# A change to a kernel

A Trainium2 kernel in Tile. Each change is traced through the code before it is run; then its result is given, and at the end why.

## The inputs

From the reference program:

~~~python
D_MODEL = 1024
BATCH = 1
SEQ = 1024
DEPTH = 2
DEC_BATCH = 8
DEC_SEQ = 8
PAST_LEN = 2048
PAGE_SIZE = 128
HEAD_DIM = 64
N_HEADS = 8
N_KV_HEADS = 2
GQA_GROUP = N_HEADS // N_KV_HEADS
D_ATTN = N_HEADS * HEAD_DIM
D_KV = N_KV_HEADS * HEAD_DIM
WINDOW = 128
BLOCK = 128
D_CONV = D_MODEL // 2
CONV_WIDTH = 31
POOL_WINDOWS = (2, 4, 8, 16)
N_POOL_GROUPS = len(POOL_WINDOWS)
POOL_GROUP_DIM = D_MODEL // N_POOL_GROUPS
POOL_BUF = max(POOL_WINDOWS) - 1
D_FF = -(-(8 * D_MODEL) // (3 * 256)) * 256
N_EVEN = (DEPTH + 1) // 2
N_ODD = DEPTH // 2
D_IN_EVEN = 2 * D_CONV + D_ATTN + 2 * D_KV
RMS_EPS = 1e-6
LN_EPS = 1e-5
NEG_INF = -1e30
kernel_name = 'hybrid_conv_swa_pool_decoder_step'
_drawn_inputs = setup_inputs
def setup_inputs(seed: int = 0) -> dict:
    key = jax.random.key(seed)
    ks = jax.random.split(key, 24)
    f32 = jnp.float32
    def nrm(k, shape, scale):
        return jax.random.normal(k, shape, f32) * scale
    win_buf = min(WINDOW, PAST_LEN)
    return {
        'x_prompt': nrm(ks[0], (BATCH, SEQ, D_MODEL), 1.0),
        'x_sample': nrm(ks[1], (DEC_BATCH, DEC_SEQ, D_MODEL), 1.0),
        'cache_conv': nrm(ks[2], (N_EVEN, DEC_BATCH, CONV_WIDTH - 1, D_CONV), 0.5),
        'cache_k': nrm(ks[3], (N_EVEN, DEC_BATCH, win_buf, N_KV_HEADS, HEAD_DIM), 1.0),
        'cache_v': nrm(ks[4], (N_EVEN, DEC_BATCH, win_buf, N_KV_HEADS, HEAD_DIM), 1.0),
        'state_pool': nrm(ks[5], (N_ODD, DEC_BATCH, POOL_BUF, D_MODEL), 1.0),
        'norm_mix': 1.0 + nrm(ks[6], (DEPTH, D_MODEL), 0.02),
        'norm_ffn': 1.0 + nrm(ks[7], (DEPTH, D_MODEL), 0.02),
        'w_in': nrm(ks[8], (N_EVEN, D_MODEL, D_IN_EVEN), D_MODEL ** -0.5),
        'q_norm': 1.0 + nrm(ks[9], (N_EVEN, HEAD_DIM), 0.02),
        'k_norm': 1.0 + nrm(ks[10], (N_EVEN, HEAD_DIM), 0.02),
        'sinks': nrm(ks[11], (N_EVEN, N_HEADS), 0.5),
        'w_dw': nrm(ks[12], (N_EVEN, CONV_WIDTH, D_CONV), CONV_WIDTH ** -0.5),
        'b_dw': nrm(ks[13], (N_EVEN, D_CONV), 0.02),
        'conv_norm_g': 1.0 + nrm(ks[14], (N_EVEN, D_CONV), 0.02),
        'conv_norm_b': nrm(ks[15], (N_EVEN, D_CONV), 0.02),
        'w_out': nrm(ks[16], (N_EVEN, D_CONV + D_ATTN, D_MODEL), (D_CONV + D_ATTN) ** -0.5),
        'w_pool': nrm(ks[17], (N_ODD, N_POOL_GROUPS, POOL_GROUP_DIM, POOL_GROUP_DIM), POOL_GROUP_DIM ** -0.5),
        'pool_scale': 1.0 + nrm(ks[18], (N_ODD, D_MODEL), 0.02),
        'w_gate': nrm(ks[19], (DEPTH, D_MODEL, D_FF), D_MODEL ** -0.5),
        'w_up': nrm(ks[20], (DEPTH, D_MODEL, D_FF), D_MODEL ** -0.5),
        'w_down': nrm(ks[21], (DEPTH, D_FF, D_MODEL), D_FF ** -0.5),
    }
def setup_inputs(seed=0):
    import zlib
    import numpy as np
    out = dict(_drawn_inputs(seed))
    spreads = {}
    factors = {'norm_ffn': 3.126,
     'q_norm': 25.55,
     'sinks': 165.458,
     'b_dw': 3.269,
     'conv_norm_g': 5.577,
     'conv_norm_b': 6.514,
     'pool_scale': 73.244}
    for name, (base, spread) in spreads.items():
        noise = np.random.default_rng([zlib.crc32(name.encode()), seed]).standard_normal(out[name].shape)
        drawn = base * np.exp(spread * noise) if base else spread * noise
        out[name] = __import__('jax').numpy.asarray(drawn.astype(out[name].dtype))
    for name, factor in factors.items():
        out[name] = (out[name] * factor).astype(out[name].dtype)
    return out
~~~

## The kernel

This version passes the check below.

~~~python
from collections import deque
from contextlib import ExitStack
import numpy as np
import concourse.bass as bass
import concourse.tile as tile
from concourse import mybir
from concourse.masks import make_identity
F32 = mybir.dt.float32
F32R = mybir.dt.float32r
BF16 = mybir.dt.bfloat16
AF = mybir.ActivationFunctionType
ALU = mybir.AluOpType
PSUM = bass.MemoryType.PSUM
P = 128
D = 1024
KT = D // P
SEQ = 1024
DEC = 8
NS = DEC * DEC
FF = 2816
FT = FF // P
CW = 31
HALO = CW - 1
CT = 4
HD = 64
NH = 8
WIN = 128
PB = 15
RMS_EPS = 1e-6
LN_EPS = 1e-5
NEG = -1e30
C0 = (0, 384, 768)
CWID = (384, 384, 320)
NC = 3
PC = (384, 384, 256)
HALF = (slice(0, 64), slice(64, 128))
IN_FIRST = ['a0', 'g0', 'k', 'a1', 'g1', 'v', 'q0', 'q1', 'q2', 'q3']
IN_FILL = ['a2', 'g2', 'a3', 'g3']
NB = 2
APART = (0, 3)
HEAD = (0, 2)
TAIL = (2, 0)
PRE = (False, True, True)
SS_PE = (False, True, True)
LATE = (False, False, False)
SQ_EARLY = (True, False, False)
EXTS_LATE = False
NT = 6
LAG = 4000.0
NORM_DVE = 0
CONV_LOW = 3000
POOL_LOW = 300
PRM = {}
def _prm_layout():
    at = 0
    for name, n in (('norm_mix', 2 * KT), ('norm_ffn', 2 * KT), ('pool_scale', KT), ('w_dw', CT * CW), ('b_dw', CT),
                    ('cn_g', CT), ('cn_b', CT), ('qg', 1), ('kg', 1), ('sinks', NH), ('sink_rows', 1), ('rcnt', 4 * 16)):
        PRM[name] = at
        at += n
    return at
NPRM = _prm_layout()
def _plan(layer):
    def mid(f):
        return [(n, layer, j) for j in range(f, f + NB) for n in ('gate', 'up')] + [('down', layer, j) for j in range(f, f + NB)]
    def apart(f, n):
        u, before = [], []
        for i in list(range(n)) * NC:
            g = f + i * NB
            gu = [(m, layer, j) for j in range(g, g + NB) for m in ('gate', 'up')]
            u += gu[:2] + before + gu[2:]
            before = [('down', layer, j) for j in range(g, g + NB)]
        return u + before
    h, t = HEAD[layer], TAIL[layer]
    u = apart(0, h) if h else []
    last = FT - t * NB
    for f in range(h * NB, last, NB):
        u += mid(f)
    if t:
        u += apart(last, t)
    return u
def _units():
    u = [('in', n) for n in IN_FIRST + IN_FILL]
    u += [('out', k) for k in range(KT)]
    return u + _plan(0) + [('pool', 0), ('pool', 1)] + _plan(1)
UNITS = _units()
def r32(ap):
    return ap.bitcast(F32)
class Paced:
    def __init__(self, engine, rate, fixed):
        self.engine, self.rate, self.fixed, self.t = engine, rate, fixed, 0.0
    def __getattr__(self, name):
        f = getattr(self.engine, name)
        def call(*a, **k):
            if name in ('matmul', 'transpose'):
                src = k.get('rhs', k.get('in_'))
                n = 1
                for d in (src.shape[1:] if name == 'matmul' else [P]):
                    n *= d
                self.t += n / 2.4 * (1 if src.dtype == F32R else 4) + 3
            else:
                n = 1
                for d in (k['out'] if 'out' in k else a[0]).shape[1:]:
                    n *= d
                self.t += n * self.rate + self.fixed
            return f(*a, **k)
        return call
class Weights:
    def __init__(self, nc, w_ap, raw_pool):
        self.nc, self.w, self.raw = nc, w_ap, raw_pool
        self.slots, self.kept = deque(), []
        self.loaded, self.next, self.ahead = deque(), 0, 1
    def add_pool(self, pool, n, name):
        self.slots.extend((pool, f"{name}{i}") for i in range(n))
    def load(self, convert=True):
        nc = self.nc
        if self.next >= len(UNITS):
            return
        slot = self.slots.popleft()
        pool, nm = slot
        raw = self.raw.tile([P, 1024], F32, tag="raw", name="raw")
        hi = pool.tile([P, 1024], F32R, tag=nm + "h", name="whi")
        lo = pool.tile([P, 1024], F32R, tag=nm + "l", name="wlo")
        nc.sync.dma_start(out=raw, in_=self.w[self.next])
        unit = UNITS[self.next]
        scale = 0.5 if unit[0] == 'in' and unit[1][0] == 'a' else 1.0
        if unit[0] != 'pool':
            self.slots.append(slot)
        else:
            self.kept.append(slot)
        self.loaded.append((hi, lo))
        self.next += 1
        def conv():
            self.S.activation(hi, raw, AF.Copy, scale=scale)
            if scale == 1.0:
                self.V.tensor_tensor(lo, raw, r32(hi), ALU.subtract)
            else:
                self.V.scalar_tensor_tensor(lo, raw, scale, r32(hi), ALU.mult, ALU.subtract)
        if not convert:
            return conv
        conv()
    def release(self):
        self.slots.extend(self.kept)
        self.kept = []
    def take(self, n):
        while len(self.loaded) < n + self.ahead and self.next < len(UNITS):
            self.load()
        return [self.loaded.popleft() for _ in range(n)]
class Act:
    def __init__(self, pool, c):
        w = CWID[c]
        self.hi, self.lo = [None, None], [None, None]
        for h in range(2):
            self.hi[h] = pool.tile([P, 4, w], F32R, tag=f"xh{c}{h}", name=f"xh{c}{h}")
            self.lo[h] = pool.tile([P, 4, w], F32R, tag=f"xl{c}{h}", name=f"xl{c}{h}")
    def __call__(self, kt):
        return self.hi[kt // 4][:, kt % 4, :], self.lo[kt // 4][:, kt % 4, :]
def body(tc, I, O):
    with ExitStack() as ctx:
        ctx.enter_context(tc.manual_schedule(engines={mybir.EngineType.PE}))
        _body(ctx, tc, I, O)
def _body(ctx, tc, I, O):
    nc = tc.nc
    V, S, T, G = Paced(nc.vector, 1.04, 65), Paced(nc.scalar, 0.85, 190), Paced(nc.tensor, 0, 0), nc.gpsimd
    cp = ctx.enter_context(tc.tile_pool(name="const", bufs=1))
    xp = ctx.enter_context(tc.tile_pool(name="xp", bufs=1))
    tp = ctx.enter_context(tc.tile_pool(name="tp", bufs=1))
    wraw = ctx.enter_context(tc.tile_pool(name="wraw", bufs=2))
    wa = ctx.enter_context(tc.tile_pool(name="wa", bufs=1))
    ps = ctx.enter_context(tc.tile_pool(name="ps", bufs=7, space=PSUM))
    st = ctx.enter_context(tc.tile_pool(name="st", bufs=1, space=PSUM))
    W = Weights(nc, I['w'], wraw)
    W.V, W.S = V, S
    W.add_pool(wa, 3, "wa")
    prm = cp.tile([P, NPRM], F32, name="prm")
    def pcol(name, i=0, n=1):
        return prm[:, PRM[name] + i:PRM[name] + i + n]
    def tmp():
        return tp.tile([P, 384], F32, tag="t", bufs=NT, name="t")
    def small(n):
        return tp.tile([P, 8], F32, tag="sm", bufs=8, name="sm")[:, :n]
    def bank():
        return ps.tile([P, 512], F32, tag="ps", name="ps")
    def sbank():
        return st.tile([P, 512], F32, tag="st", name="st")
    later, bg = [], deque()
    def flush():
        todo, later[:] = list(later), []
        for f in todo:
            f()
        pump()
    def pump(slack=0.0):
        while bg and V.t < T.t + slack:
            bg.popleft()()
        V.t = max(V.t, T.t - LAG)
    def low(n):
        return tc.high_priority(offset=-n)
    def mm3(out, pairs):
        n = len(pairs)
        for i, ((wh, wl), (xh, xl)) in enumerate(pairs):
            T.matmul(out=out, lhsT=wh, rhs=xh, start=i == 0, stop=False)
            T.matmul(out=out, lhsT=wh, rhs=xl, start=False, stop=False)
            T.matmul(out=out, lhsT=wl, rhs=xh, start=False, stop=i == n - 1)
        flush()
    def wcol(u, k):
        cs = slice(k * P, (k + 1) * P)
        return u[0][:, cs], u[1][:, cs]
    def split(dst, src):
        S.activation(dst[0], src, AF.Copy)
        V.tensor_tensor(dst[1], src, r32(dst[0]), ALU.subtract)
    def split_scaled(dst, src, g):
        S.activation(dst[0], src, AF.Identity, scale=g)
        V.scalar_tensor_tensor(dst[1], src, g, r32(dst[0]), ALU.mult, ALU.subtract)
    def rsqrt_of(r, p, w, e, then=None):
        r0 = tp.tile([P, 384], F32, tag="r0", bufs=1, name="r0")[:, :w]
        ev = (RMS_EPS, LN_EPS)[e]
        S.activation(r0, p, AF.Abs_reciprocal_sqrt, scale=-2.0, bias=eps[:, e:e + 1])
        S.activation(r, r0, AF.Square)
        def newton():
            V.scalar_tensor_tensor(r, p, -0.5 * ev, r, ALU.add, ALU.mult)
            V.scalar_tensor_tensor(r, r, 1.5, r0, ALU.add, ALU.mult)
            if then is not None:
                then()
        later.append(newton)
    class Norm:
        def __init__(self, c):
            self.c, self.w, self.n = c, CWID[c], 0
        def feed(self, src):
            if self.n == 0:
                self.sum = tp.tile([P, 384], F32, tag="ss", bufs=1, name="ss")[:, :self.w]
                S.activation(self.sum, src, AF.Square)
            else:
                q = tmp()[:, :self.w]
                S.activation(q, src, AF.Square)
                V.tensor_tensor(self.sum, self.sum, q, ALU.add)
            self.n += 1
        def on_pe(self, src):
            b = bank()[:, :self.w]
            for kt in range(KT):
                q = tmp()[:, :self.w]
                S.activation(q, src[:, kt, :], AF.Square)
                T.matmul(out=b, lhsT=ones_d, rhs=q, start=kt == 0, stop=kt == KT - 1)
            self.rs = tp.tile([P, 384], F32, tag=f"rs{self.c}", bufs=1, name="rs")[:, :self.w]
            rsqrt_of(self.rs, b, self.w, 0)
        def finish(self, then=None):
            self.rs = tp.tile([P, 384], F32, tag=f"rs{self.c}", bufs=1, name="rs")[:, :self.w]
            b = sbank()[:, :self.w]
            T.matmul(out=b, lhsT=ones_d, rhs=self.sum, start=True, stop=True)
            rsqrt_of(self.rs, b, self.w, 0, then)
    conv = tc.tile_pool(name="conv", bufs=1, side="right")
    cvp = conv.__enter__()
    acc = [cvp.tile([P, SEQ + NS], F32, tag=f"acc{i}", name=f"acc{i}") for i in range(CT)]
    convx = tc.tile_pool(name="convx", bufs=2, side="right")
    cxp = convx.__enter__()
    X = [Act(xp, c) for c in range(NC)]
    norms = [None] * NC
    Y = [None] * NC
    kv_pool = tc.tile_pool(name="kv", bufs=1)
    kvp = kv_pool.__enter__()
    kz = kvp.tile([P, 2, SEQ + NS], F32, name="kz")
    v_tok = kvp.tile([P, 9, P], F32, name="v_tok")
    x0_pool = tc.tile_pool(name="x0", bufs=1)
    x0p = x0_pool.__enter__()
    ones_d = cp.tile([P, P], F32, name="ones_d")
    V.memset(ones_d, -0.5 / D)
    eps = cp.tile([P, 2], F32, name="eps")
    V.memset(eps[:, 0:1], RMS_EPS)
    V.memset(eps[:, 1:2], LN_EPS)
    ones_h = cp.tile([P, P], F32, name="ones_h")
    V.memset(ones_h, 0.0)
    V.memset(ones_h[0:HD, 0:HD], -0.5 / HD)
    V.memset(ones_h[HD:P, HD:P], -0.5 / HD)
    ident = cp.tile([P, P], F32, name="ident")
    make_identity(nc, ident)
    ones_v = cp.tile([P, P], F32, name="ones_v")
    V.memset(ones_v, -0.5 / 512)
    x0, w0 = [], []
    for c in range(NC):
        x0.append(x0p.tile([P, KT, CWID[c]], F32, tag=f"x0{c}", name=f"x0{c}"))
        for k in range(0, KT, 2):
            nc.sync.dma_start(out=x0[c][:, k:k + 2, :], in_=I[f'x{c}'][:, k:k + 2, :])
            if c == 0 and k == 0:
                G.dma_start(out=prm, in_=I['prm'])
            if c == 0 and k in (0, 4, 6):
                w0.append(W.load(False))
    G.memset(kz[HD:P, 0, :], 0.0)
    G.memset(kz[0:HD, 1, :], 0.0)
    for kt in range(KT):
        if kt in (1, 4):
            w0.pop(0)()
        split_scaled(X[0](kt), x0[0][:, kt, :], pcol('norm_mix', kt))
    def squares(c):
        norms[c] = Norm(c)
        if not SS_PE[c]:
            for kt in range(KT):
                norms[c].feed(x0[c][:, kt, :])
    def measure(c):
        def scale():
            for kt in range(KT):
                V.tensor_tensor(x0[c][:, kt, :], x0[c][:, kt, :], norms[c].rs, ALU.mult)
                split_scaled(X[c](kt), x0[c][:, kt, :], pcol('norm_mix', kt))
        if SS_PE[c]:
            norms[c].on_pe(x0[c])
        else:
            norms[c].finish()
        if PRE[c]:
            later.append(scale)
    def scaled(b, c):
        if PRE[c]:
            return b
        t = tmp()[:, :CWID[c]]
        V.tensor_tensor(t, b, norms[c].rs, ALU.mult)
        return t
    V.tensor_scalar(pcol('qg'), pcol('qg'), HD ** -0.5, None, ALU.mult)
    def conv_taps(ct, e, es, t0, t1, then=None):
        s = acc[ct][:, SEQ:].rearrange("p (b t) -> p b t", b=DEC)
        left[ct] += CW
        def tap(k):
            left[ct] -= 1
            wk = pcol('w_dw', ct * CW + k)
            todo = [(acc[ct][:, t0:t1], e[:, t0 + k:t1 + k])]
            if t1 == SEQ:
                todo.append((s, es[:, :, k:k + DEC]))
            for dst, src in todo:
                if k == 0:
                    V.tensor_scalar(dst, src, wk, pcol('b_dw', ct), ALU.mult, ALU.add)
                else:
                    V.scalar_tensor_tensor(dst, src, wk, dst, ALU.mult, ALU.add)
        for k in range(CW):
            bg.append(lambda k=k: tap(k))
        if then is not None:
            bg.append(then)
    ln_done = [False] * NC
    left = [0] * CT
    def take_y(c):
        if Y[c] is None:
            Y[c] = Act(xp, c)
    def ln_start(c):
        w = CWID[c]
        cs = slice(C0[c], C0[c] + w)
        mb = bank()[:, :w]
        for ct in range(CT):
            T.matmul(out=mb, lhsT=ones_v, rhs=acc[ct][:, cs], start=ct == 0, stop=ct == CT - 1)
        def center():
            sqs = []
            for ct in range(CT):
                V.scalar_tensor_tensor(acc[ct][:, cs], mb, 2.0, acc[ct][:, cs], ALU.mult, ALU.add)
                sq = tmp()[:, :w]
                S.activation(sq, acc[ct][:, cs], AF.Square)
                sqs.append(sq)
            later.append(lambda: var(sqs))
        def var(sqs):
            vb = bank()[:, :w]
            for ct in range(CT):
                T.matmul(out=vb, lhsT=ones_v, rhs=sqs[ct], start=ct == 0, stop=ct == CT - 1)
            r = tp.tile([P, 384], F32, tag="r", bufs=1, name="r")[:, :w]
            rsqrt_of(r, vb, w, 1, lambda: out(r))
        def out(r):
            ts = []
            take_y(c)
            for ct in range(CT):
                t = tmp()[:, :w]
                V.tensor_tensor(t, acc[ct][:, cs], r, ALU.mult)
                S.activation(t, t, AF.Silu, scale=pcol('cn_g', ct), bias=pcol('cn_b', ct))
                ts.append(t)
            for ct in range(CT):
                split(Y[c](4 + ct), ts[ct])
            ln_done[c] = True
        later.append(center)
    def project(u, c):
        b = bank()[:, :CWID[c]]
        mm3(b, [(wcol(u, k), X[c](k)) for k in range(KT)])
        return b
    class Glu:
        def __init__(self, ct):
            self.ct = ct
            while ct > 1 and left[ct - 2]:
                if bg:
                    bg.popleft()()
                else:
                    flush()
            self.e = cxp.tile([P, HALO + SEQ], F32, tag="ext", bufs=2, name="ext")
            self.es = cxp.tile([P, DEC, HALO + DEC], F32, tag="exts", bufs=2, name="exts")
            V.memset(self.e[:, 0:HALO], 0.0)
            G.dma_start(out=self.es[:, :, 0:HALO], in_=I['cconv'][:, ct])
            self.u = W.take(2)
        def a(self, c):
            self.b = project(self.u[0], c)
        def g(self, c):
            b, bg_ = self.b, project(self.u[1], c)
            if self.ct == 0 and c == 0:
                measure(0)
            later.append(lambda: self.out(c, b, bg_))
        def out(self, c, b, bg_):
            e, es, w = self.e, self.es, CWID[c]
            th = tmp()[:, :w]
            S.activation(th, scaled(bg_, c), AF.Tanh, scale=0.5)
            ar = scaled(b, c)
            pump(1300.0)
            V.scalar_tensor_tensor(e[:, HALO + C0[c]:HALO + C0[c] + PC[c]], th[:, :PC[c]], 1.0, ar[:, :PC[c]], ALU.add, ALU.mult)
            if c == 2:
                V.scalar_tensor_tensor(es[:, :, HALO:], th[:, 256:320].rearrange("p (b t) -> p b t", b=DEC), 1.0,
                                       ar[:, 256:320].rearrange("p (b t) -> p b t", b=DEC), ALU.add, ALU.mult)
            if self.ct in APART:
                conv_taps(self.ct, e, es, C0[c], C0[c] + PC[c],
                          (lambda: later.append(lambda: ln_start(c))) if self.ct == 3 else None)
            elif c == 2:
                conv_taps(self.ct, e, es, 0, SEQ)
            if c == 2:
                G.dma_start(out=O['conv_p'][:, self.ct], in_=e[:, SEQ:])
                G.dma_start(out=O['conv_s'][:, self.ct], in_=es[:, :, DEC:])
    def head_norm(b, c, dsts, g):
        w = CWID[c]
        us, sq = scaled(b, c), tmp()[:, :w]
        S.activation(sq, us, AF.Square)
        def fin():
            m = sbank()[:, :w]
            T.matmul(out=m, lhsT=ones_h, rhs=sq, start=True, stop=True)
            r = tp.tile([P, 384], F32, tag="r", bufs=1, name="r")[:, :w]
            def out():
                for rows, dst in dsts:
                    V.scalar_tensor_tensor(dst, us[rows], g[rows], r[rows], ALU.mult, ALU.mult)
            rsqrt_of(r, m, w, 0, out)
        later.append(fin)
    def values(b, c):
        w = CWID[c]
        if PRE[c]:
            vt = tmp()[:, :w]
            S.activation(vt, b, AF.Copy)
        else:
            vt = scaled(b, c)
        if c == 2:
            G.dma_start(out=O['v_p'], in_=vt[:, 128:256])
            G.dma_start(out=O['v_s'], in_=vt[:, 256:320])
        def fin():
            tb = bank()
            nf = PC[c] // P
            for j in range(nf):
                T.transpose(out=tb[:, j * P:(j + 1) * P], in_=vt[:, j * P:(j + 1) * P], identity=ident)
            S.activation(v_tok[:, 3 * c:3 * c + nf, :], tb[:, :nf * P].rearrange("p (j d) -> p j d", d=P), AF.Copy)
            if c == 2:
                tb = bank()
                T.transpose(out=tb[0:NS, 0:P], in_=vt[:, 256:320], identity=ident)
                S.activation(v_tok[0:NS, 8, :], tb[0:NS, 0:P], AF.Copy)
        later.append(fin)
    def heads(name, u, c):
        b = project(u, c)
        w, o = CWID[c], C0[c]
        if name == 'k':
            head_norm(b, c, [(HALF[kv], kz[HALF[kv], kv, o:o + w]) for kv in range(2)], pcol('kg'))
        elif name == 'v':
            values(b, c)
        else:
            head_norm(b, c, [(slice(0, P), q_sb[:, int(name[1]), o:o + w])], pcol('qg'))
    gl = Glu(0)
    u, = W.take(1)
    for c in range(NC):
        gl.a(c)
        if c == 0:
            squares(0)
        if c + 1 < NC and SQ_EARLY[c + 1]:
            squares(c + 1)
        gl.g(c)
        if c + 1 < NC and not SQ_EARLY[c + 1]:
            squares(c + 1)
        if c + 1 < NC and not LATE[c + 1]:
            measure(c + 1)
        if c == 0:
            w0.pop(0)()
        heads('k', u, c)
        if c + 1 < NC and LATE[c + 1]:
            measure(c + 1)
            flush()
    flush()
    x0_pool.__exit__(None, None, None)
    att = tc.tile_pool(name="att", bufs=1)
    ap = att.__enter__()
    q_sb = ap.tile([P, 4, SEQ + NS], F32, name="q_sb")
    bias = ap.tile([P, NH, 2 * P], BF16, name="bias")
    bias_s = ap.tile([P, 4, 192], BF16, name="bias_s")
    for i in range(2):
        bt = ap.tile([P, 4, 256], F32, tag="P", bufs=2, name="P")
        nc.sync.dma_start(out=bt, in_=I['bias'][:, 4 * i:4 * i + 4])
        S.activation(bias[:, 4 * i:4 * i + 4], bt, AF.Copy)
    bt = ap.tile([P, 4, 256], F32, tag="P", bufs=2, name="P")
    nc.sync.dma_start(out=bt[:, :, :192], in_=I['bias_s'])
    S.activation(bias_s, bt[:, :, :192], AF.Copy)
    qbd = ap.tile([P, DEC, 2, 32], F32, name="qbd")
    G.memset(qbd, 0.0)
    for name in IN_FIRST[3:]:
        if name[0] == 'a':
            gl = Glu(int(name[1]))
            for c in range(NC):
                gl.a(c)
                gl.g(c)
        elif name[0] != 'g':
            u, = W.take(1)
            for c in range(NC):
                heads(name, u, c)
    fill = deque()
    for ct in (2, 3):
        gl = []
        def open_glu(ct=ct, gl=gl):
            gl.append(Glu(ct))
        for c in range(NC):
            def fa(c=c, gl=gl, open_glu=open_glu):
                if not gl:
                    open_glu()
                gl[0].a(c)
            fill.append(fa)
            fill.append(lambda c=c, gl=gl: gl[0].g(c))
    def filler():
        if fill:
            fill.popleft()()
        else:
            flush()
    G.dma_start(out=O['k_old'], in_=I['ck_nat'])
    G.dma_start(out=O['v_old'], in_=I['cv_nat'])
    ck = ap.tile([P, DEC, P], F32, tag="P", bufs=2, name="P")
    nc.sync.dma_start(out=ck, in_=I['ck'])
    cv = ap.tile([P, DEC, P], F32, tag="PT", bufs=2, name="PT")
    nc.sync.dma_start(out=cv, in_=I['cv'])
    filler()
    filler()
    k_new = ap.tile([P, P], F32, name="k_new")
    for kv, rows in enumerate(HALF):
        G.dma_start(out=O['k_p'][rows], in_=kz[rows, kv, SEQ - P:SEQ])
        G.dma_start(out=O['k_s'][rows], in_=kz[rows, kv, SEQ:])
        S.activation(k_new[rows, 0:NS], kz[rows, kv, SEQ:], AF.Copy)
        S.activation(k_new[rows, NS:], kz[rows, kv, 0:P - NS], AF.Copy)
    def softmax(pt, m, sink, n, w):
        es_, den = small(4), small(4)
        V.tensor_scalar(m, m, -1.0, None, ALU.mult)
        V.tensor_tensor(es_, m, sink, ALU.add)
        for g in range(n):
            S.activation(pt[:, g, :w], pt[:, g, :w], AF.Exp, bias=m[:, g:g + 1], accum_out=den[:, g:g + 1])
        S.activation(es_, es_, AF.Exp)
        def over():
            V.tensor_tensor(den, den, es_, ALU.add)
            V.reciprocal(den, den)
            for g in range(n):
                if g < NORM_DVE:
                    V.tensor_scalar(pt[:, g, :w], pt[:, g, :w], den[:, g:g + 1], None, ALU.mult)
                else:
                    S.activation(pt[:, g, :w], pt[:, g, :w], AF.Identity, scale=den[:, g:g + 1])
        later.append(over)
    for kv in range(2):
        rows = slice(kv * HD, kv * HD + HD)
        V.tensor_copy(qbd[rows, :, kv, :].rearrange("p b (g t) -> p b g t", g=4),
                      q_sb[rows, :, SEQ:].rearrange("p g (b t) -> p b g t", b=DEC))
    p_s = ap.tile([P, 4, 192], F32, tag="P", bufs=2, name="P")
    m_s = small(4)
    for t in range(4):
        b = bank()
        for bb in range(2):
            T.matmul(out=b[bb * 64:bb * 64 + 64, 0:P], lhsT=qbd[:, 2 * t + bb].rearrange("p v r -> p (v r)"),
                     rhs=ck[:, 2 * t + bb, :], start=True, stop=True)
        T.matmul(out=b[:, P:2 * P], lhsT=qbd[:, 2 * t:2 * t + 2].rearrange("p b v r -> p (b v r)"), rhs=k_new,
                 start=True, stop=True)
        V.tensor_tensor_reduce(out=p_s[:, t, 0:192], in0=b[:, 0:192], in1=bias_s[:, t, :], scale=1.0, scalar=pcol('sink_rows'),
                               op0=ALU.add, op1=ALU.max, accum_out=m_s[:, t:t + 1])
    softmax(p_s, m_s, pcol('sink_rows').broadcast_to([P, 4]), 4, 192)
    filler()
    pts = ap.tile([P, 2, 512], F32, tag="PT", bufs=2, name="PT")
    tb, tb2 = bank(), bank()
    for t in range(4):
        T.transpose(out=tb[:, t * P:(t + 1) * P], in_=p_s[:, t, 0:P], identity=ident)
        T.transpose(out=tb2[0:NS, t * P:(t + 1) * P], in_=p_s[:, t, P:192], identity=ident)
    S.activation(pts[:, 0, :], tb, AF.Copy)
    V.tensor_copy(pts[0:NS, 1, :], tb2[0:NS, :])
    def sample_out():
        av = bank()
        for b in range(DEC):
            T.matmul(out=av[:, b * 64:b * 64 + 64], lhsT=cv[:, b, :], rhs=pts[:, 0, b * 64:b * 64 + 64], start=b == 0,
                     stop=False, skip_group_check=True)
        T.matmul(out=av, lhsT=v_tok[0:NS, 8, :], rhs=pts[0:NS, 1, :], start=False, stop=True, skip_group_check=True)
        for kv in range(2):
            rows = slice(kv * HD, kv * HD + HD)
            src = av[rows, :].rearrange("p (b v g t) -> p v g b t", b=DEC, v=2, g=4)[:, kv]
            dst = q_sb[rows, :, SEQ:].rearrange("p g (b t) -> p g b t", b=DEC)
            for g in range(4):
                S.activation(dst[:, g], src[:, g], AF.Copy)
    steps = [(n, gp) for n in range(8) for gp in range(2)]
    probs, pts_of, avs = {}, {}, {}
    def scores(i):
        n, gp = steps[i]
        nk = P if n == 0 else 2 * P
        pt = probs[i] = ap.tile([P, 4, 256], F32, tag="P", bufs=2, name="P")
        m = small(4)
        for gi in range(2):
            g = 2 * gp + gi
            b = bank().rearrange("p (v k) -> p v k", v=2)
            T.matmul(out=b[:, :, :nk], lhsT=q_sb[:, g, n * P:(n + 1) * P], rhs=kz[:, :, (n + 1) * P - nk:(n + 1) * P],
                     start=True, stop=True)
            for kv in range(2):
                V.tensor_tensor_reduce(out=pt[:, 2 * gi + kv, :nk], in0=b[:, kv, :nk], in1=bias[:, 2 * g + kv, 256 - nk:],
                                       scale=1.0, scalar=pcol('sinks', 2 * g + kv), op0=ALU.add, op1=ALU.max,
                                       accum_out=m[:, 2 * gi + kv:2 * gi + kv + 1])
        softmax(pt, m, pcol('sinks', gp * 4, 4), 4, nk)
    def turn(i):
        n, gp = steps[i]
        pt = probs.pop(i)
        ptt = pts_of[i] = ap.tile([P, 2, 2, 2, P], F32, tag="PT", bufs=2, name="PT")
        for j in range(1 if n == 0 else 2):
            tb = bank()
            for x in range(4):
                T.transpose(out=tb[:, x * P:(x + 1) * P], in_=pt[:, x, j * P:(j + 1) * P], identity=ident)
            S.activation(ptt[:, j], tb.rearrange("p (g v q) -> p v g q", g=2, v=2), AF.Copy)
    def values_out(i):
        n, gp = steps[i]
        nh = 1 if n == 0 else 2
        if gp == 0:
            avs[n] = bank()
        ptt, av = pts_of.pop(i), avs[n]
        for j in range(nh):
            for kv, rows in enumerate(HALF):
                T.matmul(out=av[rows, gp * 256:gp * 256 + 256], lhsT=v_tok[:, n + 1 - nh + j, rows],
                         rhs=ptt[:, j, kv].rearrange("p g q -> p (g q)"), start=j == 0, stop=j == nh - 1,
                         skip_group_check=True)
        if gp == 1:
            S.activation(q_sb[:, :, n * P:(n + 1) * P], av.rearrange("p (g q) -> p g q", g=4), AF.Copy)
    scores(0)
    filler()
    sample_out()
    scores(1)
    def attn_split(c):
        take_y(c)
        src = q_sb[:, :, C0[c]:C0[c] + CWID[c]]
        split((Y[c].hi[0], Y[c].lo[0]), src)
    for i in range(16):
        if i != 15:
            filler()
        if i == 14:
            attn_split(0)
        turn(i)
        if i + 2 < 16:
            scores(i + 2)
        values_out(i)
    while fill:
        filler()
    attn_split(1)
    attn_split(2)
    convx.__exit__(None, None, None)
    att.__exit__(None, None, None)
    kv_pool.__exit__(None, None, None)
    rp = ctx.enter_context(tc.tile_pool(name="res", bufs=1))
    wb = ctx.enter_context(tc.tile_pool(name="wb", bufs=1))
    W.add_pool(wb, 3, "wb")
    W.ahead = 2
    res = []
    for c in range(NC):
        r = rp.tile([P, KT, CWID[c]], F32, name=f"res{c}")
        nc.sync.dma_start(out=r, in_=I[f'x{c}'])
        res.append(r)
    def kblock(units, src, c, after=None):
        for o in range(KT):
            b = bank()[:, :CWID[c]]
            mm3(b, [(wcol(u, o), src(j)) for j, u in enumerate(units)])
            V.tensor_tensor(res[c][:, o, :], b, res[c][:, o, :], ALU.add)
            if after is not None:
                after(c, o)
    def feed(c, o, gname, goff):
        if o == 0:
            norms[c] = Norm(c)
            X[c] = Act(xp, c)
        split_scaled(X[c](o), res[c][:, o, :], pcol(gname, goff + o))
        norms[c].feed(res[c][:, o, :])
    ua = W.take(3)
    for c in range(NC):
        kblock(ua, Y[c], c)
    while bg or any(left):
        if bg:
            bg.popleft()()
        else:
            flush()
    W.ahead = 0
    uc = W.take(5)
    W.ahead = 2
    for c in range(NC):
        while not ln_done[c]:
            flush()
        kblock(uc, lambda j, c=c: Y[c](3 + j), c, after=lambda c, o: later.append(lambda: feed(c, o, 'norm_ffn', 0)))
        if c < NC - 1:
            later.append(lambda c=c: later.append(norms[c].finish))
    flush()
    flush()
    conv.__exit__(None, None, None)
    hp = ctx.enter_context(tc.tile_pool(name="h", bufs=1, side="right"))
    def gate_up(ug, uu, h, j, c):
        w = CWID[c]
        bg = bank()[:, :w]
        mm3(bg, [(wcol(ug, k), X[c](k)) for k in range(KT)])
        if not hasattr(norms[c], 'rs'):
            norms[c].finish()
            flush()
        rs = norms[c].rs
        t, t2 = tmp()[:, :w], tmp()[:, :w]
        V.tensor_tensor(t, bg, rs, ALU.mult)
        S.activation(t, t, AF.Silu)
        bu = bank()[:, :w]
        mm3(bu, [(wcol(uu, k), X[c](k)) for k in range(KT)])
        V.tensor_tensor(t2, bu, rs, ALU.mult)
        V.tensor_tensor(t, t, t2, ALU.mult)
        split((h[0][:, j, :w], h[1][:, j, :w]), t)
    def hidden(i):
        return [hp.tile([P, NB, 384], F32R, tag=f"h{n}{i}", name=f"h{n}{i}") for n in 'hl']
    def hsrc(h, c):
        return lambda j: (h[0][:, j, :CWID[c]], h[1][:, j, :CWID[c]])
    def ffn(layer, before, after, done):
        def apart(n, final):
            wait = []
            for c in range(NC):
                if not final:
                    before(c)
                for b in range(n):
                    h = hidden(len(seen) % 2)
                    seen.append(h)
                    for j in range(NB):
                        gate_up(*W.take(2), h, j, c)
                        if wait:
                            wait.pop()()
                    def finish(h=h, c=c, b=b):
                        last = final and b == n - 1
                        kblock(W.take(NB), hsrc(h, c), c, after=after if last else None)
                        if last:
                            done(c)
                    wait.append(finish)
            wait.pop()()
        seen = []
        head, tail = HEAD[layer], TAIL[layer]
        if head:
            apart(head, False)
        else:
            for c in range(NC):
                before(c)
        end = FT // NB - tail
        for b in range(head, end):
            hs = [hidden(c) for c in range(NC)]
            last = not tail and b == end - 1
            for j in range(NB):
                ug, uu = W.take(2)
                for c in range(NC):
                    gate_up(ug, uu, hs[c], j, c)
            ud = W.take(NB)
            for c in range(NC):
                kblock(ud, hsrc(hs[c], c), c, after=after if last else None)
                if last:
                    done(c)
        if tail:
            apart(tail, True)
    hist = [hp.tile([P, 16 + PB + 384], F32, name=f"hist{i}") for i in range(2)]
    for t in hist:
        V.memset(t[:, 0:16], 0.0)
    ext = [t[:, 16:] for t in hist]
    halo = hp.tile([P, KT, PB], F32, name="halo")
    V.memset(halo, 0.0)
    def sums(e, g, n):
        cur, wd = e, 1
        for lev in range(g + 1):
            lo = PB - (2 ** (g + 1) - 2 * wd)
            nx = ptmp()
            if len(e.shape) == 3:
                nx = nx[:, :DEC * (PB + n)].rearrange("p (b t) -> p b t", b=DEC)
                V.tensor_tensor(nx[:, :, lo:], cur[:, :, lo:], cur[:, :, lo - wd:PB + n - wd], ALU.add)
            else:
                V.tensor_tensor(nx[:, lo:PB + n], cur[:, lo:PB + n], cur[:, lo - wd:PB + n - wd], ALU.add)
            cur, wd = nx, 2 * wd
        return cur, 1.0 / wd
    def pool_in(c):
        norms[c].finish()
        flush()
        X[c] = Act(xp, c)
        with low(POOL_LOW):
            r = norms[c].rs
            n = PC[c]
            for kt in range(KT):
                g = kt // 2
                gain = pcol('norm_mix', KT + kt)
                e, d = ext[kt % 2], ptmp()
                V.tensor_copy(e[:, 0:PB], halo[:, kt, :])
                V.scalar_tensor_tensor(e[:, PB:PB + n], res[c][:, kt, :n], gain, r[:, :n], ALU.mult, ALU.mult)
                V.tensor_copy(halo[:, kt, :], e[:, n:n + PB])
                s, inv = ptmp(), 0.5 / 2 ** g
                w = 2 * 2 ** g
                if g == 0:
                    V.tensor_tensor(s[:, PB:PB + n], e[:, PB:PB + n], e[:, PB - 1:PB - 1 + n], ALU.add)
                else:
                    V.tensor_tensor_scan(s[:, 0:PB + n], e[:, 0:PB + n], hist[kt % 2][:, 16 - w:16 - w + PB + n], 0.0,
                                         ALU.add, ALU.subtract)
                V.scalar_tensor_tensor(d[:, 0:n], s[:, PB:PB + n], inv, e[:, PB:PB + n], ALU.mult, ALU.subtract)
                if c == 0:
                    t = small16()
                    V.tensor_tensor(t, s[:, PB:PB + 16], pcol('rcnt', 16 * g, 16), ALU.mult)
                    V.tensor_tensor(d[:, 0:16], t, e[:, PB:PB + 16], ALU.subtract)
                if c == 2:
                    es = ptmp()[:, :DEC * (PB + DEC)].rearrange("p (b t) -> p b t", b=DEC)
                    G.dma_start(out=es[:, :, 0:PB], in_=I['spool'][:, kt])
                    V.scalar_tensor_tensor(es[:, :, PB:], res[c][:, kt, 256:].rearrange("p (b t) -> p b t", b=DEC), gain,
                                           r[:, 256:].rearrange("p (b t) -> p b t", b=DEC), ALU.mult, ALU.mult)
                    s, inv = sums(es, g, DEC)
                    V.scalar_tensor_tensor(d[:, 256:320].rearrange("p (b t) -> p b t", b=DEC), s[:, :, PB:], inv,
                                           es[:, :, PB:], ALU.mult, ALU.subtract)
                    G.dma_start(out=O['pool_s'][:, kt], in_=es[:, :, DEC:])
                split(X[c](kt), d[:, :CWID[c]])
            if c == 2:
                G.dma_start(out=O['pool_p'], in_=halo)
    def small16():
        return hp.tile([P, 16], F32, tag="s16", bufs=2, name="s16")
    def ptmp():
        return hp.tile([P, 400], F32, tag="pt", bufs=4, name="pt")
    up = []
    def pool_mix(c):
        d = X[c]
        for o in range(KT):
            g = o // 2
            b = bank()[:, :CWID[c]]
            mm3(b, [(wcol(up[g // 2], ((g % 2) * 2 + k) * 2 + o % 2), d(2 * g + k)) for k in range(2)])
            V.scalar_tensor_tensor(res[c][:, o, :], b, pcol('pool_scale', o), res[c][:, o, :], ALU.mult, ALU.add)
            feed(c, o, 'norm_ffn', KT)
        if c == NC - 1:
            W.release()
    def feed_sq(c, o):
        if o == 0:
            norms[c] = Norm(c)
        norms[c].feed(res[c][:, o, :])
    def emit_y(c, o):
        if o % 2 == 1:
            nc.sync.dma_start(out=O[f'y{c}'][:, o - 1:o + 1, :], in_=res[c][:, o - 1:o + 1, :])
    ffn(0, lambda c: None, feed_sq, lambda c: later.append(lambda: pool_in(c)))
    flush()
    up.extend(W.take(2))
    ffn(1, pool_mix, emit_y, lambda c: None)
_OUT = {'conv_p': (P, CT, HALO), 'conv_s': (P, CT, DEC, HALO), 'k_p': (P, P), 'v_p': (P, P), 'k_s': (P, NS), 'v_s': (P, NS),
        'k_old': (DEC, 120, P), 'v_old': (DEC, 120, P), 'pool_p': (P, KT, PB), 'pool_s': (P, KT, DEC, PB),
        'y0': (P, KT, 384), 'y1': (P, KT, 384), 'y2': (P, KT, 320)}
def layout(inp):
    f = np.float32
    A = {}
    x = np.concatenate([inp['x_prompt'][0], inp['x_sample'].reshape(NS, D)], 0)
    xt = x.T.reshape(KT, P, SEQ + NS).transpose(1, 0, 2)
    for c in range(NC):
        A[f'x{c}'] = xt[:, :, C0[c]:C0[c] + CWID[c]]
    def kcols(w):
        return w.reshape(KT, P, P).transpose(1, 0, 2).reshape(P, KT * P)
    w_in = inp['w_in'][0]
    w_out = inp['w_out'][0]
    heads = w_out[512:].reshape(2, 4, HD, D)
    units = []
    for u in UNITS:
        if u[0] == 'in':
            n = u[1]
            if n[0] == 'a':
                w = w_in[:, int(n[1]) * P:int(n[1]) * P + P]
            elif n[0] == 'g':
                w = w_in[:, 512 + int(n[1]) * P:512 + int(n[1]) * P + P]
            elif n[0] == 'q':
                j = int(n[1])
                w = np.concatenate([w_in[:, 1024 + j * HD:1024 + (j + 1) * HD], w_in[:, 1024 + (4 + j) * HD:1024 + (5 + j) * HD]], 1)
            elif n == 'k':
                w = w_in[:, 1536:1664]
            else:
                w = w_in[:, 1664:1792]
            units.append(kcols(w))
        elif u[0] == 'out':
            k = u[1]
            units.append(heads[:, k].reshape(P, D) if k < 4 else w_out[(k - 4) * P:(k - 3) * P])
        elif u[0] in ('gate', 'up'):
            w = inp['w_gate' if u[0] == 'gate' else 'w_up'][u[1]]
            units.append(kcols(w[:, u[2] * P:(u[2] + 1) * P]))
        elif u[0] == 'down':
            units.append(inp['w_down'][u[1]][u[2] * P:(u[2] + 1) * P])
        else:
            w = inp['w_pool'][0][2 * u[1]:2 * u[1] + 2]
            units.append(w.reshape(2, 2, P, 256).transpose(2, 0, 1, 3).reshape(P, 1024))
    A['w'] = np.stack(units)
    def cols(v):
        return v.reshape(-1, P).T
    prm = np.zeros((P, NPRM), f)
    def put(name, a):
        prm[:, PRM[name]:PRM[name] + a.shape[1]] = a
    put('norm_mix', cols(inp['norm_mix']))
    put('norm_ffn', cols(inp['norm_ffn']))
    put('pool_scale', cols(inp['pool_scale']))
    put('w_dw', inp['w_dw'][0].reshape(CW, CT, P).transpose(2, 1, 0).reshape(P, CT * CW))
    put('b_dw', cols(inp['b_dw']))
    put('cn_g', cols(inp['conv_norm_g']))
    put('cn_b', cols(inp['conv_norm_b']))
    put('qg', np.tile(inp['q_norm'][0], 2)[:, None])
    put('kg', np.tile(inp['k_norm'][0], 2)[:, None])
    put('sinks', np.tile(inp['sinks'][0].reshape(2, 4).T.reshape(1, NH), (P, 1)))
    put('sink_rows', np.tile(np.repeat(inp['sinks'][0], DEC), 2)[:, None])
    pos = np.arange(16)
    put('rcnt', np.tile(np.concatenate([1.0 / np.minimum(w, pos + 1) for w in (2, 4, 8, 16)]).astype(f)[None], (P, 1)))
    A['prm'] = prm
    slopes = np.array([2.0 ** -(h + 1) for h in range(NH)])
    i, j = np.arange(P)[:, None], np.arange(2 * P)[None]
    dist = P + i - j
    ok = (dist >= 0) & (dist < WIN)
    by_g = slopes.reshape(2, 4).T.reshape(1, NH, 1)
    A['bias'] = np.where(ok[:, None], -by_g * dist[:, None], NEG).astype(f)
    bs = np.full((4, 2, NH, DEC, 192), NEG, f)
    t = np.arange(DEC)[:, None]
    for tl in range(4):
        for bb in range(2):
            b = 2 * tl + bb
            dist = np.full((DEC, 192), -1.0)
            dist[:, :P] = P + t - np.arange(P)[None]
            dist[:, P + b * DEC:P + (b + 1) * DEC] = t - np.arange(DEC)[None]
            ok = (dist >= 0) & (dist < WIN)
            bs[tl, bb] = np.where(ok[None], -slopes[:, None, None] * dist[None], NEG)
    A['bias_s'] = bs.reshape(4, P, 192).transpose(1, 0, 2)
    A['cconv'] = inp['cache_conv'][0].reshape(DEC, HALO, CT, P).transpose(3, 2, 0, 1)
    ck, cv = inp['cache_k'][0].reshape(DEC, WIN, P), inp['cache_v'][0].reshape(DEC, WIN, P)
    A['ck'] = ck.transpose(2, 0, 1)
    A['cv'] = cv.transpose(1, 0, 2)
    A['ck_nat'] = ck[:, DEC:]
    A['cv_nat'] = cv[:, DEC:]
    A['spool'] = inp['state_pool'][0].reshape(DEC, PB, KT, P).transpose(3, 2, 0, 1)
    return {k: np.ascontiguousarray(v) for k, v in A.items()}
def unlayout(r):
    y = np.concatenate([r['y0'], r['y1'], r['y2']], 2)
    y = y.transpose(2, 1, 0).reshape(SEQ + NS, D)
    c = np.ascontiguousarray
    def kv_s(old, new):
        new = new.T.reshape(DEC, DEC, P)
        return c(np.concatenate([old, new], 1).reshape(1, DEC, WIN, 2, HD))
    return (c(y[:SEQ].reshape(1, SEQ, D)), c(y[SEQ:].reshape(DEC, DEC, D)),
            c(r['conv_p'].transpose(2, 1, 0).reshape(1, 1, HALO, 512)),
            c(r['k_p'].T.reshape(1, 1, WIN, 2, HD)), c(r['v_p'].T.reshape(1, 1, WIN, 2, HD)),
            c(r['pool_p'].transpose(2, 1, 0).reshape(1, 1, PB, D)),
            c(r['conv_s'].transpose(2, 3, 1, 0).reshape(1, DEC, HALO, 512)),
            kv_s(r['k_old'], r['k_s']), kv_s(r['v_old'], r['v_s']),
            c(r['pool_s'].transpose(2, 3, 1, 0).reshape(1, DEC, PB, D)))
def kernel(**inputs):
    import concourse.bacc as bacc
    from concourse.bass_utils import run_bass_kernel_spmd
    arrays = layout({k: np.asarray(v) for k, v in inputs.items()})
    nc = bacc.Bacc("TRN2", target_bir_lowering=False, num_devices=1)
    ins = {k: nc.dram_tensor(k, a.shape, F32, kind="ExternalInput").ap() for k, a in arrays.items()}
    outs = {k: nc.dram_tensor("o_" + k, s, F32, kind="ExternalOutput").ap() for k, s in _OUT.items()}
    with tile.TileContext(nc) as tc:
        body(tc, ins, outs)
    r = run_bass_kernel_spmd(nc, [arrays], core_ids=[0])
    return unlayout({k: r.results[0]["o_" + k] for k in _OUT})
~~~

## The check

Each version is built for the chip and then run in the instruction-level simulator with its race detector on. The run must end, and the outputs must be finite and agree with the reference within bounds. A version can fail by a data race, a semaphore race, a deadlock, NaN or inf, wrong values, a read of memory that it has not written, or a refusal by the build. The simulator fills memory that was never written with NaN and refuses most reads of bytes that still belong to an earlier tile. Tile gives a tile its slot at its first write; tiles of one tag take their slots in the order in which the code first writes them, while other ready work may be reordered; a deadlock over slots is found when the kernel is built.

## Change 1, to the kernel above

~~~diff
--- before.py
+++ after.py
@@ -62,26 +62,30 @@
 def _plan(layer):
     def mid(f):
         return [(n, layer, j) for j in range(f, f + NB) for n in ('gate', 'up')] + [('down', layer, j) for j in range(f, f + NB)]
-    def apart(f, n):
+    def apart(f, n, early):
         u, before = [], []
         for i in list(range(n)) * NC:
             g = f + i * NB
             gu = [(m, layer, j) for j in range(g, g + NB) for m in ('gate', 'up')]
-            u += gu[:2] + before + gu[2:]
+            if early and i == 0:
+                u += before + gu
+            else:
+                u += gu[:2] + before + gu[2:]
             before = [('down', layer, j) for j in range(g, g + NB)]
         return u + before
     h, t = HEAD[layer], TAIL[layer]
-    u = apart(0, h) if h else []
+    u = apart(0, h, True) if h else []
     last = FT - t * NB
     for f in range(h * NB, last, NB):
         u += mid(f)
     if t:
-        u += apart(last, t)
+        u += apart(last, t, False)
     return u
 def _units():
     u = [('in', n) for n in IN_FIRST + IN_FILL]
     u += [('out', k) for k in range(KT)]
-    return u + _plan(0) + [('pool', 0), ('pool', 1)] + _plan(1)
+    first = _plan(0)
+    return u + first[:-NB] + [('pool', 0), ('pool', 1)] + first[-NB:] + _plan(1)
 UNITS = _units()
 def r32(ap):
     return ap.bitcast(F32)
@@ -226,7 +230,7 @@
             self.c, self.w, self.n = c, CWID[c], 0
         def feed(self, src):
             if self.n == 0:
-                self.sum = tp.tile([P, 384], F32, tag="ss", bufs=1, name="ss")[:, :self.w]
+                self.sum = tp.tile([P, 384], F32, tag="ss", bufs=2, name="ss")[:, :self.w]
                 S.activation(self.sum, src, AF.Square)
             else:
                 q = tmp()[:, :self.w]
@@ -705,12 +709,13 @@
         return [hp.tile([P, NB, 384], F32R, tag=f"h{n}{i}", name=f"h{n}{i}") for n in 'hl']
     def hsrc(h, c):
         return lambda j: (h[0][:, j, :CWID[c]], h[1][:, j, :CWID[c]])
-    def ffn(layer, before, after, done):
-        def apart(n, final):
-            wait = []
+    def ffn(layer, before, after, done, pending=()):
+        def apart(n, final, wait):
             for c in range(NC):
                 if not final:
                     before(c)
+                    if wait:
+                        wait.pop()()
                 for b in range(n):
                     h = hidden(len(seen) % 2)
                     seen.append(h)
@@ -724,11 +729,11 @@
                         if last:
                             done(c)
                     wait.append(finish)
-            wait.pop()()
-        seen = []
+            return wait
+        seen = [None] * layer
         head, tail = HEAD[layer], TAIL[layer]
         if head:
-            apart(head, False)
+            apart(head, False, pending).pop()()
         else:
             for c in range(NC):
                 before(c)
@@ -746,7 +751,7 @@
                 if last:
                     done(c)
         if tail:
-            apart(tail, True)
+            return apart(tail, True, [])
     hist = [hp.tile([P, 16 + PB + 384], F32, name=f"hist{i}") for i in range(2)]
     for t in hist:
         V.memset(t[:, 0:16], 0.0)
@@ -806,7 +811,7 @@
     def small16():
         return hp.tile([P, 16], F32, tag="s16", bufs=2, name="s16")
     def ptmp():
-        return hp.tile([P, 400], F32, tag="pt", bufs=4, name="pt")
+        return hp.tile([P, 400], F32, tag="pt", bufs=3, name="pt")
     up = []
     def pool_mix(c):
         d = X[c]
@@ -825,10 +830,9 @@
     def emit_y(c, o):
         if o % 2 == 1:
             nc.sync.dma_start(out=O[f'y{c}'][:, o - 1:o + 1, :], in_=res[c][:, o - 1:o + 1, :])
-    ffn(0, lambda c: None, feed_sq, lambda c: later.append(lambda: pool_in(c)))
-    flush()
+    pending = ffn(0, lambda c: None, feed_sq, lambda c: later.append(lambda: pool_in(c)))
     up.extend(W.take(2))
-    ffn(1, pool_mix, emit_y, lambda c: None)
+    ffn(1, pool_mix, emit_y, lambda c: None, pending)
 _OUT = {'conv_p': (P, CT, HALO), 'conv_s': (P, CT, DEC, HALO), 'k_p': (P, P), 'v_p': (P, P), 'k_s': (P, NS), 'v_s': (P, NS),
         'k_old': (DEC, 120, P), 'v_old': (DEC, 120, P), 'pool_p': (P, KT, PB), 'pool_s': (P, KT, DEC, PB),
         'y0': (P, KT, 384), 'y1': (P, KT, 384), 'y2': (P, KT, 320)}
~~~

### Trace

1. The diff, in order.
 - `_plan.apart` gains `early`: in the head, iterations with `i == 0` put `before` ahead of all of `gu`. This touches the order of `UNITS`, so the DRAM rows of `w`.
 - `_units` moves `('pool', 0), ('pool', 1)` in front of the last `NB` = 2 units of layer 0.
 - Tag `ss`: `bufs` 1 to 2, 384 F32.
 - `ffn` takes `pending`; head `apart` pops `wait` after `before(c)`; tail `apart` returns its last closure unrun.
 - `seen = [None] * layer` shifts the parity of the tags `hh0/hl0/hh1/hl1`.
 - Tag `pt`: `bufs` 4 to 3, 400 F32.
 - The final `flush()` between layers goes; `pending` goes to layer 1.

2. Does the order of units still match the order of takes? Layer 0: `HEAD[0]` = 0, `TAIL[0]` = 2, `last` = 18. The tail's i runs 0,1,0,1,0,1 and its list ends with down20, down21. These are `first[-2:]`, so the list reads gate21, up21, pool0, pool1, down20, down21, then layer 1. In code, `apart(tail, True, [])` takes up to gate21/up21, `up.extend(W.take(2))` takes pool0/pool1, `pool_mix(0)` takes nothing, and the pending `finish` takes down20/down21. It matches.

3. Layer 1 head, n = 2. Plan: i=0 with `before` empty gives gu(0,1). i=1 gives gate2, up2, down0, down1, gate3, up3. Next i=0 gives down2, down3, then gu(0,1) again. Code at c=0: the pending closure leaves `wait` empty, b=0 takes two pairs, b=1 takes gate2/up2, pops the b=0 closure (down0/down1), then takes gate3/up3. At c=1, after `pool_mix(1)`, the pop takes down2/down3, then the gates. At the end, `.pop()()` takes the final downs. It matches for c=2 as well.

4. Could the weight slots lock up? Six slots; two are kept for the pool units, which leaves four. `take(2)` with `ahead` = 2 loads up to two units past the taken pair. When down20/down21 load, the queue gives them the slots of down18/down19, whose `kblock` is already issued. When gate0/up0 load, they get gate21/up21's slots, also already used. Every later take finds the pair four units back already read. `W.release()` still follows the last matmul of `pool_mix(2)`. Closed.

5. Does `pool_mix(2)` find its input? The pending closure runs `kblock(..., after=feed_sq)` for c=2, then `done(2)`, which appends `pool_in(2)` to `later`. The first `mm3` of `gate_up` for c=0 in layer 1 ends in `flush()`, and this runs `pool_in(2)`. `pool_mix(2)` comes two chunks later. `pool_in(0)` and `pool_in(1)` were flushed in layer 0's tail, at j=1 of c=1 and of c=2. So the lost `flush()` has nothing to carry.

6. Two sums open at once? `pool_mix(0)` opens `norms[0].sum`, then the pending closure opens `norms[2].sum`. `norms[2].finish()` runs inside the flush, and `norms[0].finish()` after it. Two live tiles of tag `ss`, `bufs=2`. `pool_mix(1)` opens a third only after both matmuls are issued. The single `st` bank is read by the newton of norm 2, which the flush within `pool_in` issues before norm 0's matmul. Closed.

7. Hidden tiles: layer 0's tail makes six, so its last has index 5, tags ending in 1. Layer 1 starts with `len(seen)` = 1, so its first head tile would also use parity 1. The pending closure, which reads the old parity-1 tile, is called before that tile is made. At the next tile, parity 0 has been read in full. So tag 1 is rewritten only behind reads that come earlier in PE order. No cycle there.

8. Does `pt` with three slots carry `pool_in`? Requests per kt: `d = ptmp()`, `s = ptmp()`, and for c = 2 also `es`, and one `nx` per level in `sums`. Slots go at first write, in code order: `s`, `d`, `es`, nx0, nx1, and so on. For c = 0 and 1 only `s` and `d` exist per kt; three slots are ample.

9. c = 2, kt = 0, g = 0, one level: `s` is written, `d[:, 0:n]` is written from `s`, and `s` is then free. `es` takes a slot from the DMA. nx0 is written from `es`. Live: `d`, `es`, nx0 = 3. Then `d[:, 256:320]` is written from nx0 and `es`, `split` reads `d`, and all are released. It fits exactly. kt = 1 is the same.

10. c = 2, kt = 2, g = 1: `for lev in range(g + 1)` has two trips. Trip 0 writes nx0 from `es`. Trip 1 writes nx1 by `V.tensor_tensor(nx[:, :, lo:], cur[:, :, lo:], cur[:, :, lo - wd:PB + n - wd], ALU.add)` with `cur` = nx0. At that write:
 - nx0 is held, since this very instruction is its reader;
 - `es` is held, read later by the `ALU.subtract` and by the DMA to `O['pool_s']`;
 - `d` is held, written again at `d[:, 256:320]` and read by `split(X[c](kt), d[:, :CWID[c]])`.
 Three slots are all occupied, and nx1 needs a fourth.

11. Can reordering free one? `d`'s first write, `d[:, 0:n]`, stands before `es`'s DMA in the code, so by the order of first writes `d` already has its slot. Its release needs the write of `d[:, 256:320]`, which needs nx1. `es` needs the same subtract. nx0 needs the add into nx1. Each release waits on nx1 and nx1 waits on a release. At kt = 7, g = 3, the same count is met again: `d`, `es`, the previous level and the new one.

12. Space: `ss` adds 384·4 = 1536 bytes per partition, `pt` gives back 400·4 = 1600. The total does not grow, so a refusal for space is not expected from this.

13. Weighed: the unit order, the moved downs, the sums and the hidden parity all hold. The cut of `pt` to three slots meets four simultaneously live tiles in `pool_in(2)` from kt = 2 on, on every schedule. The forecast is a deadlock over slots, found at the build.

Verdict before the run: it deadlocks (chance of passing: 3 in 100).

### Result

The version deadlocked.

~~~text
DeadlockException: Deadlock detected!
Tile pt_10958 (needed by I-10959, InstTensorTensor from kernel.py::109) is waiting for a slot of tag 'pt' (without tag= or offset=, a tile's tag is its name) of pool 'h' (bufs=3); all of that tag's slots are held by pt_10946, pt_10953, pt_10956.
Tile xh20_11955 (needed by I-11959, InstActivation from kernel.py::109) is waiting for a slot of tag 'xh20' (without tag= or offset=, a tile's tag is its name) of pool 'xp' (bufs=1); all of that tag's slots are held by xh20_10910.
Tile whi_12133 (needed by I-12136, InstActivation from kernel.py::109) is waiting for a slot of tag 'wa1h' of pool 'wa' (bufs=1); all of that tag's slots are held by whi_11878.
Tile raw_12210 (needed by I-12213, InstDMACopy from kernel.py::127) is waiting for a slot of tag 'raw' (without tag= or offset=, a tile's tag is its name) of pool 'wraw' (bufs=2); all of that tag's slots are held by raw_12132, raw_12138.
Tile whi_12139 (needed by I-12142, InstActivation from kernel.py::109) is waiting for a slot of tag 'wa2h' of pool 'wa' (bufs=1); all of that tag's slots are held by whi_11884.
If the tiles on a line above must be live at the same time, raise bufs= for their tag or give some of them another tag.
  line 944, in kernel: with tile.TileContext(nc) as tc:
~~~

## Trying a fix

Steps 10 and 11 found it: waiting pt_10958 is nx1, and the holders pt_10946, pt_10953 and pt_10956 are d, es and nx0, at bufs=3. The sample window must finish before d takes a slot; restoring four slots would cost 1600 bytes.

~~~diff
--- before.py
+++ after.py
@@ -785,4 +785,13 @@
                 V.scalar_tensor_tensor(e[:, PB:PB + n], res[c][:, kt, :n], gain, r[:, :n], ALU.mult, ALU.mult)
                 V.tensor_copy(halo[:, kt, :], e[:, n:n + PB])
+                if c == 2:
+                    es = ptmp()[:, :DEC * (PB + DEC)].rearrange("p (b t) -> p b t", b=DEC)
+                    G.dma_start(out=es[:, :, 0:PB], in_=I['spool'][:, kt])
+                    V.scalar_tensor_tensor(es[:, :, PB:], res[c][:, kt, 256:].rearrange("p (b t) -> p b t", b=DEC), gain,
+                                           r[:, 256:].rearrange("p (b t) -> p b t", b=DEC), ALU.mult, ALU.mult)
+                    s, inv = sums(es, g, DEC)
+                    V.scalar_tensor_tensor(d[:, 256:320].rearrange("p (b t) -> p b t", b=DEC), s[:, :, PB:], inv,
+                                           es[:, :, PB:], ALU.mult, ALU.subtract)
+                    G.dma_start(out=O['pool_s'][:, kt], in_=es[:, :, DEC:])
                 s, inv = ptmp(), 0.5 / 2 ** g
                 w = 2 * 2 ** g
@@ -797,13 +806,4 @@
                     V.tensor_tensor(t, s[:, PB:PB + 16], pcol('rcnt', 16 * g, 16), ALU.mult)
                     V.tensor_tensor(d[:, 0:16], t, e[:, PB:PB + 16], ALU.subtract)
-                if c == 2:
-                    es = ptmp()[:, :DEC * (PB + DEC)].rearrange("p (b t) -> p b t", b=DEC)
-                    G.dma_start(out=es[:, :, 0:PB], in_=I['spool'][:, kt])
-                    V.scalar_tensor_tensor(es[:, :, PB:], res[c][:, kt, 256:].rearrange("p (b t) -> p b t", b=DEC), gain,
-                                           r[:, 256:].rearrange("p (b t) -> p b t", b=DEC), ALU.mult, ALU.mult)
-                    s, inv = sums(es, g, DEC)
-                    V.scalar_tensor_tensor(d[:, 256:320].rearrange("p (b t) -> p b t", b=DEC), s[:, :, PB:], inv,
-                                           es[:, :, PB:], ALU.mult, ALU.subtract)
-                    G.dma_start(out=O['pool_s'][:, kt], in_=es[:, :, DEC:])
                 split(X[c](kt), d[:, :CWID[c]])
             if c == 2:
~~~

With the sample block first, each level holds es, the old sum and the new one: three. The closing subtract holds es, the last sum and d: three again. The prompt's s then takes a freed slot. The two writes to d cover separate columns, and no space is added. The risk is a second fault in the moved unit order or the deferred closure, which the build stop could have hidden; a recount finds none. Chance of passing: 86 in 100.

The patched version passed the check.

The patched version passed, so three `pt` slots were too few for the old order of first writes in `pool_in(2)` and suffice for the new one; it was not run on a chip. It cures the fault and keeps the whole change, giving up the prompt sums' place ahead of the sample DMA at c = 2. "must finish before d takes a slot" is too strong: `bufs=4` in `ptmp` would remove the cycle too, if its 1600 bytes fit. In the patch the levels of `sums` come before d takes its slot, and the block's closing subtract is d's first write. The first level holds two tiles, not three, because `cur` is then `es` itself.

## Why change 1 failed

A tile keeps its slot until its last use, so at each first write a tag needs a slot for the new tile and one for every earlier tile whose last use cannot come before that write. The rule comes from how Tile gives slots at the first write, and the message applies it. In the starting kernel the fourth slot in `ptmp` protected these lines, with the prompt block ahead of the sample block.

On a chip. The build stops while the instructions are being ordered, so no program exists and nothing reaches a chip.

The trace in hindsight. Steps 10 and 11 decided it, and both hold: the first counted the live tiles, the second closed the cycle. The deadlock does not itself confirm the unit order, the moved downs or the hidden parity of steps 2 to 7; the patched version keeps those lines and passed.

To carry over. When a change lowers `bufs` on a tag, adds a tile to it, or moves its first writes or last uses, count at each first write the new tile and the earlier tiles of the tag whose last use cannot come before it, in the branch and loop trip that holds the most, including tiles finished only after a helper such as `sums` returns.
